# A change to a kernel

A Trainium2 kernel in Tile for eight cores. Each change is traced through the code before it is run; then its result is given, and at the end why.

## The inputs

From the reference program:

~~~python
D_MODEL = 1024
BATCH = 1
SEQ = 4096
DEPTH = 1
MEM_LEN = 256
EPS = 1e-6
LRU_WIDTH = D_MODEL
LRU_HEADS = 8
LRU_HEAD_DIM = LRU_WIDTH // LRU_HEADS
CONV_WIDTH = 4
LRU_C = 8.0
GLA_HEADS = 4
GLA_DV = D_MODEL // 8
GLA_DK = GLA_DV // 2
GLA_V_WIDTH = GLA_HEADS * GLA_DV
GLA_K_WIDTH = GLA_HEADS * GLA_DK
GLA_RANK = 16
GLA_TAU = 16.0
GLA_CHUNK = 64
XA_HEADS = 4
XA_HEAD_DIM = D_MODEL // 8
XA_WIDTH = XA_HEADS * XA_HEAD_DIM
MIX_WIDTH = LRU_WIDTH + GLA_V_WIDTH + XA_WIDTH
IN_SIZES = (LRU_WIDTH, GLA_K_WIDTH, GLA_K_WIDTH, GLA_V_WIDTH, GLA_RANK, XA_WIDTH, MIX_WIDTH)
IN_WIDTH = LRU_WIDTH + 2 * GLA_K_WIDTH + GLA_V_WIDTH + GLA_RANK + XA_WIDTH + MIX_WIDTH
kernel_name = "hybrid_rglru_gla_memxattn_parallel_heads"
_first_inputs = setup_float32
_narrow_inputs = setup_float32
~~~

The reference program's inputs, by name, type and shape, before any split over the cores:

~~~text
x: bfloat16 [1, 4096, 1024]
mem: bfloat16 [1, 256, 1024]
norm_g: bfloat16 [1, 1024]
mem_norm_g: bfloat16 [1, 1024]
w_in: bfloat16 [1, 1024, 4624]
conv_w: bfloat16 [1, 4, 1024]
conv_b: bfloat16 [1, 1024]
lru_w_a: bfloat16 [1, 8, 128, 128]
lru_b_a: bfloat16 [1, 8, 128]
lru_w_i: bfloat16 [1, 8, 128, 128]
lru_b_i: bfloat16 [1, 8, 128]
lru_lambda: bfloat16 [1, 1024]
gla_w_g2: bfloat16 [1, 16, 256]
gla_b_g: bfloat16 [1, 256]
gla_norm_g: bfloat16 [1, 512]
w_mem_kv: bfloat16 [1, 1024, 1024]
w_out: bfloat16 [1, 2048, 1024]
final_norm_g: bfloat16 [1024]
~~~

## The kernel

This version passes the check below.

~~~python
import contextlib
import numpy as np
import concourse.bass as bass
from concourse import mybir
from concourse.libnrt import PhysicalAddress, get_dma_mask_from_physical, logical_to_physical_core_id
ACT = mybir.ActivationFunctionType
ALU = mybir.AluOpType
AX = mybir.AxisListType
F32 = mybir.dt.float32
F32R = mybir.dt.float32r
BF16 = mybir.dt.bfloat16
F16 = mybir.dt.float16
U8 = mybir.dt.uint8
ALL = ("core_a", "core_b", "hbm")
GROUPS = [list(range(8))]
T = 512
NB = 4
EPS = 1e-6
def input_shard_spec():
    return {"x": (None, ALL, None), "w_mem_kv": (None, None, ALL)}
def _tables():
    import ml_dtypes
    ident = np.eye(128, dtype=np.float32)
    j = np.arange(128)[:, None]
    i = np.arange(128)[None, :]
    cm = np.tile((j <= i).astype(np.uint8)[:, None, :], (1, 4, 1)).reshape(128, 512)
    sm = np.ones((128, 512), np.float32)
    sm[:, ::128] = 0.0
    rk = np.zeros((8, 128, 88), np.float32)
    for p in range(8):
        rk[p, :, p] = 1.0
        if p > 0:
            rk[p, :, 8 + p - 1] = 1.0
        rk[p, :, 16:24] = (np.arange(8) < p)
        for r in range(8):
            for r2 in range(8):
                rk[p, :, 24 + r * 8 + r2] = 1.0 if r < r2 < p else 0.0
    return ident.astype(ml_dtypes.bfloat16), ident.astype(np.float16), cm, sm, rk
def kernel(tc, ins, outs):
    nc = tc.nc
    es = contextlib.ExitStack()
    with es:
        E = mybir.EngineType
        es.enter_context(tc.manual_schedule(engines={E.PE, E.Activation, E.DVE}))
        _body(tc, nc, es, ins, outs[0])
def _to_rank0(tc, cc, rec, src):
    for arm in tc.SwitchCoreId([mybir.EngineType.Pool], n=128):
        rank = arm.logical % 8
        group = [logical_to_physical_core_id(arm.logical - rank + r, arm.node_id_4, trn_type="TRN2") for r in range(8)]
        mask = get_dma_mask_from_physical(group[rank], group[0])
        pa = PhysicalAddress.from_phys(group[0])
        w = 1024 // len(cc.sems)
        for n, sem in enumerate(cc.sems):
            cc.remote_dma(rec[:, rank, n * w:(n + 1) * w], src[:, n * w:(n + 1) * w], remote_sem=sem,
                          pid=pa.pnc, routing_id=pa.rid, dma_engine_mask=mask)
        if rank == 0:
            inc = sum(bin(get_dma_mask_from_physical(g, group[0])).count("1") for g in group)
            for n, sem in enumerate(cc.sems):
                cc.wait_inc(sem, inc, acquire=[rec[:, :, n * w:(n + 1) * w]])
def _body(tc, nc, es, ins, out):
    ident_d, identh_d, cm_d, sm_d, rk_d = [nc.inline_tensor(a, name=f"tab{i}") for i, a in enumerate(_tables())]
    cst = es.enter_context(tc.sbuf_pool(name="cst", bufs=1))
    ps = es.enter_context(tc.psum_pool(name="ps", bufs=1))
    wpool = es.enter_context(tc.sbuf_pool(name="wp", bufs=5))
    wk = es.enter_context(tc.sbuf_pool(name="wk", bufs=2))
    lru_cm = tc.sbuf_pool(name="lru", bufs=1)
    lru = lru_cm.__enter__()
    early_cm = tc.sbuf_pool(name="early", bufs=1)
    early = early_cm.__enter__()
    def pt(shape, dt, tag, name):
        return ps.tile(shape, dt, tag=tag, bufs=4, name=name)
    xs = wpool.tile([128, NB, 1024], BF16, tag="w", name="xs")
    xv = ins["x"][0].rearrange("(b p) d -> p b d", p=128)
    for b in range(NB):
        nc.sync.dma_start(out=xs[:, b, :], in_=xv[:, b, :])
    eps_t = cst.tile([128, 1], F32, name="eps_t")
    nc.vector.memset(eps_t[:], EPS)
    warm = cst.tile([128, 1], F32, name="warm")
    nc.scalar.activation(warm[:], eps_t[:], ACT.Sqrt)
    ngr = cst.tile([8, 128], BF16, name="ngr")
    nc.scalar.dma_start(out=ngr[:], in_=ins["norm_g"][:].rearrange("o (k p) -> (o k) p", p=128))
    identh = cst.tile([128, 128], F16, name="identh")
    nc.scalar.dma_start(out=identh[:], in_=identh_d[:])
    ident = cst.tile([128, 128], BF16, name="ident")
    nc.scalar.dma_start(out=ident[:], in_=ident_d[:])
    win = ins["w_in"][0].rearrange("(k p) n -> p k n", p=128)
    def load_w(c0, n, parts=1):
        t = wpool.tile([128, 8, n], BF16, tag="w", name=f"w{c0}")
        s = n // parts
        for i in range(parts):
            nc.sync.dma_start(out=t[:, :, i * s:(i + 1) * s], in_=win[:, :, c0 + i * s:c0 + (i + 1) * s])
        return t
    wu = [load_w(0, 512, 2)]
    memx = wpool.tile([128, 2, 1024], BF16, tag="w", name="memx")
    nc.sync.dma_start(out=memx[:], in_=ins["mem"][0].rearrange("(b p) d -> p b d", p=128))
    wu.append(load_w(512, 512))
    wa = cst.tile([128, 8, 128], BF16, name="wa")
    wi = cst.tile([128, 8, 128], BF16, name="wi")
    nc.sync.dma_start(out=wa[:], in_=ins["lru_w_a"][0].rearrange("h i j -> i h j"))
    nc.sync.dma_start(out=wi[:], in_=ins["lru_w_i"][0].rearrange("h i j -> i h j"))
    wkv = cst.tile([128, 8, 128], BF16, name="wkv")
    nc.sync.dma_start(out=wkv[:], in_=ins["w_mem_kv"][0].rearrange("(k p) n -> p k n", p=128))
    wgl = cst.tile([128, 8, 16], BF16, name="wgl")
    prow = [cst.tile([48, 128], BF16, name=f"prow{i}") for i in range(2)]
    PO = {}
    r0 = 0
    def prm(name, ap, n):
        nonlocal r0
        nc.gpsimd.dma_start(out=prow[r0 // 48][r0 % 48:r0 % 48 + n, :], in_=ap)
        PO[name] = r0
        r0 += n
    prm("mg", ins["mem_norm_g"][:].rearrange("o (k p) -> (o k) p", p=128), 8)
    prm("cb", ins["conv_b"][:].rearrange("o (k p) -> (o k) p", p=128), 8)
    prm("cw", ins["conv_w"][0].rearrange("w (k p) -> (w k) p", p=128), 32)
    prm("ba", ins["lru_b_a"][0], 8)
    prm("bi", ins["lru_b_i"][0], 8)
    prm("lam", ins["lru_lambda"][:].rearrange("o (k p) -> (o k) p", p=128), 8)
    prm("bg", ins["gla_b_g"][:].rearrange("o (k p) -> (o k) p", p=128), 2)
    prm("gn", ins["gla_norm_g"][:].rearrange("o (k p) -> (o k) p", p=128), 4)
    nc.gpsimd.dma_start(out=wgl[:], in_=win[:, :, 2048:2064])
    wg2 = cst.tile([16, 256], BF16, name="wg2")
    nc.gpsimd.dma_start(out=wg2[:], in_=ins["gla_w_g2"][0])
    kdz = cst.tile([128, 4, T], BF16, name="kdz")
    nc.gpsimd.memset(kdz[:], 0.0)
    att = cst.tile([128, 4, T], BF16, name="att")
    nc.gpsimd.memset(att[:], 0.0)
    sm = cst.tile([128, 512], F32, name="sm")
    nc.gpsimd.dma_start(out=sm[:], in_=sm_d[:])
    pid = nc.gpsimd.partition_id()
    rk = cst.tile([128, 88], F32, name="rk")
    nc.gpsimd.dma_start(out=rk[:], in_=rk_d[bass.ds(pid, 1), :, :].rearrange("o p f -> (o p) f"))
    cm = cst.tile([128, 512], U8, name="cm")
    nc.sync.dma_start(out=cm[:], in_=cm_d[:])
    wqk = load_w(1024, 512)
    wv = load_w(1536, 512)
    wgx = load_w(2064, 512)
    fng = cst.tile([128, 1024], BF16, name="fng")
    nc.sync.dma_start(out=fng[:], in_=ins["final_norm_g"][:].partition_broadcast(128))
    ones = cst.tile([128, 1], BF16, name="ones")
    nc.vector.memset(ones[:], 1.0)
    mhalf = cst.tile([128, 16], F32, name="mhalf")
    nc.vector.memset(mhalf[:], -0.5)
    sz = cst.tile([128, 4, 2, 128], BF16, name="sz")
    gam = cst.tile([128, 8], F32, name="gam")
    def rstd_of(ss, n):
        rs = wk.tile([128, 1], F32, tag="rs", bufs=4, name="rs")
        nc.scalar.activation(rs[:], ss, ACT.Sqrt, bias=eps_t[:], scale=1.0 / n)
        rr = wk.tile([128, 1], F32, tag="rr", bufs=8, name="rr")
        nc.vector.reciprocal(rr[:], rs[:])
        return rr
    def sumsq(src):
        junk = early.tile([128, 1024], BF16, tag="junk", bufs=1, name="junk")
        ss = wk.tile([128, 1], F32, tag="ss", bufs=4, name="ss")
        nc.scalar.activation(junk[:], src, ACT.Square, accum_out=ss[:])
        return rstd_of(ss[:], 1024)
    def scaled(src, rr):
        h = early.tile([128, 1024], F16, tag="h", bufs=2, name="h")
        nc.vector.tensor_scalar(h[:], src, rr[:], None, ALU.mult)
        return h
    def h_T(h):
        tp = pt([128, 8, 128], F16, "aux", "tp")
        for k in range(8):
            nc.tensor.transpose(tp[:, k, :], h[:, k * 128:(k + 1) * 128], identh[:])
        return tp
    def g_evac(tp, g, dst):
        g = g.unsqueeze(2).to_broadcast([128, 8, 128])
        nc.vector.tensor_tensor(dst, tp[:], g, ALU.mult)
    hT = cst.tile([128, 8, T], F16, name="hT")
    mT = early.tile([128, 8, 256], F16, name="mT")
    glr = cst.tile([16, T], BF16, name="glr")
    pu = [pt([128, T], F32, "mm", "pu") for _ in range(4)]
    def u_q(b, *ms):
        sl = slice(128 * b, 128 * b + 128)
        for m in ms:
            for k in range(8):
                nc.tensor.matmul(pu[m][:, sl], lhsT=wu[0][:, k, m * 128:(m + 1) * 128], rhs=hT[:, k, sl],
                                 start=(k == 0), stop=(k == 7))
    par = cst.tile([128, 48], F32, name="par")
    srcs = [(xs[:, b, :], gam[:], hT[:, :, b * 128:(b + 1) * 128]) for b in range(NB)]
    srcs += [(memx[:, b, :], par[:, 0:8], mT[:, :, b * 128:(b + 1) * 128]) for b in range(2)]
    tps = {}
    wz = cst.tile([128, T], BF16, name="wz")
    nc.vector.memset(wz[:], 0.0)
    def warm_pe(n):
        for _ in range(n):
            nc.tensor.matmul(pu[3][:], lhsT=wz[:, 0:128], rhs=wz[:], start=True, stop=True)
    par2 = cst.tile([128, 30], F32, name="par2")
    def params(i, dst):
        n = dst.shape[1]
        pp = pt([128, n], F32, "aux", "pp")
        nc.tensor.matmul(pp[:], lhsT=prow[i][0:n, :], rhs=identh[0:n, 0:n], start=True, stop=True)
        nc.vector.tensor_copy(dst[:], pp[:])
    warm_pe(9)
    for b in range(NB):
        h = scaled(srcs[b][0], sumsq(srcs[b][0]))
        if b == 2:
            u_q(0, 0, 1)
        if b == 3:
            u_q(0, 2, 3)
            u_q(1, 0)
        tps[b] = h_T(h)
        if b == 0:
            pn = pt([128, 8], F32, "aux", "pn")
            nc.tensor.matmul(pn[:], lhsT=ngr[:], rhs=identh[0:8, 0:8], start=True, stop=True)
        if b == 1:
            nc.vector.tensor_copy(gam[:], pn[:])
        if b > 0:
            g_evac(tps[b - 1], *srcs[b - 1][1:])
        if b < 2:
            warm_pe(1)
    u_q(1, 1, 2, 3)
    u_q(2, 0, 1, 2, 3)
    g_evac(tps[3], *srcs[3][1:])
    params(0, par)
    for b in (4, 5):
        tps[b] = scaled(srcs[b][0], sumsq(srcs[b][0]))
    def col(name, k=0, n=1):
        i = PO[name] + k
        return par[:, i:i + n] if i < 48 else par2[:, i - 48:i - 48 + n]
    def proj(w, off, n=128):
        p = pt([n, T], F32, "mm", "pmm")
        for k in range(8):
            nc.tensor.matmul(p[:], lhsT=w[:, k, off:off + n], rhs=hT[:, k, :], start=(k == 0), stop=(k == 7))
        return p
    uT = lru.tile([128, 8, 3 + T], BF16, name="uT")
    mlt = uT[:, :, 3:]
    uc = lru.tile([128, 8, T], BF16, tag="uc", name="uc")
    aa = lru.tile([128, 8, T], F32, name="aa")
    bx = lru.tile([128, 8, T], BF16, name="bx")
    sumr = cst.tile([128, 8], F32, name="sumr")
    hs = cst.tile([128, 24], BF16, name="hs")
    tcv = {}
    def uevac(m, p):
        nc.scalar.copy(uT[:, m, 3:], p[:])
        nc.gpsimd.tensor_copy(hs[:, 3 * m:3 * m + 3], uT[:, m, T:T + 3])
        w0 = PO["cw"] + m
        t = lru.tile([128, T], BF16, tag="tcv", bufs=3, name="tcv")
        nc.gpsimd.tensor_scalar(t[:, 3:], uT[:, m, 3:T], par[:, w0:w0 + 1], col("cb", m), ALU.mult, ALU.add)
        tcv[m] = t
    def conv(*ms):
        for kk in range(1, 4):
            for m in ms:
                w0 = PO["cw"] + m
                dst = uc[:, m, 3:] if kk == 3 else tcv[m][:, 3:]
                nc.vector.scalar_tensor_tensor(dst, uT[:, m, 3 + kk:kk + T], par[:, w0 + 8 * kk:w0 + 8 * kk + 1], tcv[m][:, 3:], ALU.mult, ALU.add)
    def gates(m):
        pr = pt([128, T], F32, "aux", "pr")
        nc.tensor.matmul(pr[:, 3:], lhsT=wa[:, m, :], rhs=uc[:, m, 3:], start=True, stop=True)
        pi = pt([128, T], F32, "aux", "pi")
        nc.tensor.matmul(pi[:, 3:], lhsT=wi[:, m, :], rhs=uc[:, m, 3:], start=True, stop=True)
        return pr, pi
    def tanhs(m, g):
        nc.scalar.activation(aa[:, m, 3:], g[0][:, 3:], ACT.Tanh, bias=hb[:, m:m + 1], scale=0.5, accum_out=sumr[:, m:m + 1])
        nc.scalar.activation(bx[:, m, 3:], g[1][:, 3:], ACT.Tanh, bias=hb[:, 8 + m:9 + m], scale=0.5)
    def bx0(m):
        nc.vector.scalar_tensor_tensor(bx[:, m, 3:], bx[:, m, 3:], 1.0, uc[:, m, 3:], ALU.add, ALU.mult)
    def exps(m):
        a2 = lru.tile([128, T], F32, tag="a2", bufs=2, name="a2")
        if m > 4:
            nc.scalar.activation(a2[:, 3:], aa[:, m, 3:], ACT.Exp, bias=cc2[:, m:m + 1], scale=cc2[:, m:m + 1])
        nc.scalar.activation(aa[:, m, 3:], aa[:, m, 3:], ACT.Exp, bias=cc1[:, m:m + 1], scale=cc1[:, m:m + 1])
        if m <= 4:
            nc.gpsimd.tensor_tensor(a2[:, 3:], aa[:, m, 3:], aa[:, m, 3:], ALU.mult)
        nc.gpsimd.tensor_scalar(mlt[:, m, 3:], a2[:, 3:], -0.25, 0.25, ALU.mult, ALU.add)
    spl = lru.tile([128, 2, T], F32, tag="spl", name="spl")
    pg = pt([16, T], F32, "aux", "pg")
    for m in range(4):
        u_q(3, m)
        uevac(m, pu[m])
        if m == 1:
            conv(0, 1)
    for k in range(8):
        nc.tensor.matmul(pg[:], lhsT=wgl[:, k, :], rhs=hT[:, k, :], start=(k == 0), stop=(k == 7))
    nc.scalar.copy(glr[:], pg[:])
    params(1, par2)
    hb = cst.tile([128, 16], F32, name="hb")
    nc.vector.tensor_scalar(hb[:], col("ba", 0, 16), 0.5, None, ALU.mult)
    nbg = cst.tile([128, 2], F32, name="nbg")
    nc.vector.tensor_scalar(nbg[:], col("bg", 0, 2), -1.0, None, ALU.mult)
    for b in (4, 5):
        g_evac(h_T(tps[b]), *srcs[b][1:])
    conv(2, 3)
    splam = cst.tile([128, 8], F32, name="splam")
    nc.scalar.activation(splam[:], col("lam", 0, 8), ACT.Softplus, scale=-1.0)
    cc1 = cst.tile([128, 8], F32, name="cc1")
    cc2 = cst.tile([128, 8], F32, name="cc2")
    nc.vector.tensor_scalar(cc2[:], splam[:], -8.0, None, ALU.mult)
    ccT = cst.tile([128, 8], F32, name="ccT")
    nc.vector.tensor_scalar(cc1[:], splam[:], -4.0, None, ALU.mult)
    nc.vector.tensor_scalar(ccT[:], splam[:], -4.0 * T, None, ALU.mult)
    for t in range(2):
        pl = pt([128, T], F32, "aux", "pl")
        nc.tensor.matmul(pl[:], lhsT=wg2[:, t * 128:(t + 1) * 128], rhs=glr[:], start=True, stop=True)
        nc.scalar.activation(spl[:, t, :], pl[:], ACT.Softplus, bias=nbg[:, t:t + 1], scale=-1.0)
    cum = cst.tile([128, 2, T], F32, name="cum")
    kva = cst.tile([128, 8, 256], F32R, name="kva")
    kvs = cst.tile([128, 256], F32R, name="kvs")
    G = {}
    for m in range(4, 8):
        p = proj(wu[1], (m - 4) * 128)
        uevac(m, p)
        if m == 5:
            kvp = pt([128, 256], F32, "aux", "kvp")
            for k in range(8):
                nc.tensor.matmul(kvp[:], lhsT=wkv[:, k, :], rhs=mT[:, k, :], start=(k == 0), stop=(k == 7))
            nc.scalar.copy(kvs[:], kvp[:])
        G[m - 4] = gates(m - 4)
        if m >= 5:
            tanhs(m - 5, G[m - 5])
        if m % 2:
            conv(m - 1, m)
    with tc.collective(replica_groups=GROUPS, shared_outs=[kva[:]], sems=1) as cc:
        inc = cc.remote_dma_broadcast_einops(kva[:], kvs[:], remote_sem=cc.sems[0], repeat="R p f -> S p R f")
        cc.wait_inc(cc.sems[0], inc, acquire=[kva[:]])
    hr = cst.tile([128, 8, 24], BF16, name="hr")
    with tc.collective(replica_groups=GROUPS, shared_outs=[hr[:]], sems=1) as cc:
        inc = cc.remote_dma_broadcast_einops(hr[:], hs[:], remote_sem=cc.sems[0], repeat="R p f -> S p R f")
        cc.wait_inc(cc.sems[0], inc, acquire=[hr[:]])
    for t in range(2):
        nc.vector.tensor_tensor_scan(cum[:, t, :], sm[:], spl[:, t, :], 0.0, ALU.mult, ALU.add)
    qs = lru.tile([128, 2, T], BF16, tag="qs", name="qs")
    ks = lru.tile([128, 2, T], BF16, tag="ks", name="ks")
    vs = cst.tile([128, 4, 512], BF16, name="vs")
    c4 = cum[:].rearrange("p t (c i) -> p t c i", i=128)
    dm = spl
    sdec = cst.tile([128, 3, 2, 4], F32, name="sdec")
    dml = wk.tile([128, 2, 4], F32, tag="dml", bufs=1, name="dml")
    eq = lru.tile([128, 2, T], BF16, tag="eq", name="eq")
    ek = lru.tile([128, 2, T], BF16, tag="ek", name="ek")
    ld = cst.tile([128, 2], F32, name="ld")
    qd = cst.tile([128, 2, T], BF16, name="qd")
    for i in range(4):
        if i == 0:
            tanhs(3, G[3])
        p = proj(wqk, 128 * i)
        G[4 + i] = gates(4 + i)
        if i < 2:
            nc.vector.tensor_scalar(qs[:, i, :], p[:], 0.125, None, ALU.mult)
        else:
            nc.vector.tensor_copy(ks[:, i - 2, :], p[:])
        tanhs(4 + i, G[4 + i])
        exps(i)
        if i == 0:
            nc.vector.tensor_tensor(dml[:], c4[:, :, :, 63], c4[:, :, :, 127], ALU.subtract)
            nc.vector.tensor_reduce(ld[:], c4[:, :, :, 127], AX.X, ALU.add)
            for t in range(2):
                nc.vector.tensor_tensor(dm[:, t, :].rearrange("p (c i) -> p c i", i=128), c4[:, t],
                                        c4[:, t, :, 63:64].to_broadcast([128, 4, 128]), ALU.subtract)
        if i == 1:
            nc.scalar.activation(sdec[:, 0], c4[:, :, :, 63], ACT.Exp, scale=-1.0 / 16)
            nc.scalar.activation(sdec[:, 1], dml[:], ACT.Exp, scale=1.0 / 16)
            nc.scalar.activation(sdec[:, 2], c4[:, :, :, 127], ACT.Exp, scale=-1.0 / 16)
        if i == 2:
            nc.scalar.activation(ek[:], dm[:], ACT.Exp, scale=1.0 / 16)
            nc.scalar.activation(eq[:], dm[:], ACT.Exp, scale=-1.0 / 16)
    def pv_tile(c):
        p = pt([128, T], F32, "mm", "pv")
        for k in range(8):
            nc.tensor.matmul(p[:], lhsT=hT[:, k, c * 128:(c + 1) * 128], rhs=wv[:, k, :], start=(k == 0), stop=(k == 7))
        nc.scalar.copy(vs[:, c, :], p[:])
    for t in range(2):
        for hh in range(2):
            sl = slice(64 * hh, 64 * hh + 64)
            nc.vector.tensor_tensor(kdz[sl, 2 * t + hh, :], ks[sl, t, :], ek[sl, t, :], ALU.mult)
    for t in range(2):
        nc.vector.tensor_tensor(qd[:, t, :], qs[:, t, :], eq[:, t, :], ALU.mult)
    pv_tile(0)
    exps(4)
    hsel = wk.tile([128, 24, 8], F32, tag="hsel", bufs=1, name="hsel")
    nc.vector.tensor_tensor(hsel[:], hr[:].rearrange("p r f -> p f r"),
                            rk[:, 8:16].unsqueeze(1).to_broadcast([128, 24, 8]), ALU.mult)
    halo = wk.tile([128, 24], F32, tag="halo", bufs=1, name="halo")
    nc.vector.tensor_reduce(halo[:], hsel[:], AX.X, ALU.add)
    nc.vector.tensor_copy(uT[:, :, 0:3], halo[:].rearrange("p (m c) -> p m c", c=3))
    ct = wk.tile([128, 2, 8, 3], F32, tag="ct", bufs=1, name="ct")
    def wcol(name, k=0, n=8):
        return col(name, k, n).unsqueeze(2).to_broadcast([128, n, 3])
    for kk in range(4):
        nc.vector.tensor_tensor(ct[:, 1], uT[:, :, kk:kk + 3], wcol("cw", 8 * kk), ALU.mult)
        nc.vector.tensor_tensor(ct[:, 0] if kk < 3 else uc[:, :, 0:3], ct[:, 1], wcol("cb") if kk == 0 else ct[:, 0], ALU.add)
    pv_tile(1)
    exps(5)
    pv_tile(2)
    exps(6)
    ph = pt([128, 2, 8, 3], F32, "aux", "ph")
    for m in range(8):
        nc.tensor.matmul(ph[:, 0, m, :], lhsT=wa[:, m, :], rhs=uc[:, m, 0:3], start=True, stop=True)
        nc.tensor.matmul(ph[:, 1, m, :], lhsT=wi[:, m, :], rhs=uc[:, m, 0:3], start=True, stop=True)
    nc.vector.scalar_tensor_tensor(ct[:].rearrange("p a m c -> p (a m) c"), ph[:].rearrange("p a m c -> p (a m) c"), 0.5,
                                   hb[:].unsqueeze(2).to_broadcast([128, 16, 3]), ALU.mult, ALU.add)
    exps(7)
    for m in range(8):
        bx0(m)
    nc.scalar.activation(ct[:, 0], ct[:, 0], ACT.Tanh)
    nc.scalar.activation(bx[:, :, 0:3], ct[:, 1], ACT.Tanh)
    pv_tile(3)
    qx = cst.tile([128, 4, T], F32R, name="qx")
    def qx_tile(h):
        p = proj(wgx, h * 128)
        nc.scalar.copy(qx[:, h, :], p[:])
    krT = cst.tile([128, 2, 4, 128], BF16, name="krT")
    for t in range(2):
        tp = pt([128, 4, 128], F32, "aux", "ktp")
        for c in range(4):
            for hh in range(2):
                nc.tensor.matmul(tp[:, c, :], lhsT=kdz[:, 2 * t + hh, c * 128:(c + 1) * 128], rhs=ident[:], start=(hh == 0), stop=(hh == 1))
        nc.scalar.copy(krT[:, t], tp[:])
    ae = cst.tile([128, 8, 2], F32, name="ae")
    sr3 = wk.tile([128, 8], F32, tag="sr3", bufs=1, name="sr3")
    nc.vector.tensor_reduce(sr3[:], ct[:, 0], AX.X, ALU.add)
    nc.vector.tensor_tensor(sumr[:], sumr[:], sr3[:], ALU.add)
    apre = wk.tile([128, 8], F32, tag="apre", bufs=1, name="apre")
    nc.vector.tensor_tensor(apre[:], sumr[:], cc1[:], ALU.mult)
    nc.vector.tensor_tensor(apre[:], apre[:], ccT[:], ALU.add)
    nc.scalar.activation(ae[:, :, 0], apre[:], ACT.Exp)
    nc.vector.scalar_tensor_tensor(ct[:, 0], ct[:, 0], 1.0, cc1[:].unsqueeze(2).to_broadcast([128, 8, 3]), ALU.add, ALU.mult)
    nc.scalar.activation(aa[:, :, 0:3], ct[:, 0], ACT.Exp)
    nc.scalar.activation(ct[:, 1], ct[:, 0], ACT.Exp, scale=2.0)
    nc.vector.tensor_scalar(mlt[:, :, 0:3], ct[:, 1], -0.25, 0.25, ALU.mult, ALU.add)
    nc.vector.scalar_tensor_tensor(bx[:, :, 0:3], bx[:, :, 0:3], 1.0, uc[:, :, 0:3], ALU.add, ALU.mult)
    early_cm.__exit__(None, None, None)
    kv = cst.tile([128, 4, 2, 128], BF16, name="kv")
    st = cst.tile([128, 2, 128], F32, name="st")
    gs = cst.tile([128, 130], F32, name="gs")
    gr = cst.tile([128, 8, 130], F32, name="gr")
    ar = cst.tile([128, 9, 16], F32, name="ar")
    nc.gpsimd.memset(ar[:, 0, :], 0.0)
    for h in range(4):
        if h == 2:
            qx_tile(0)
        pa = pt([128, T], F32, "aux", "pa")
        for c in range(4):
            cs = slice(c * 128, c * 128 + 128)
            nc.tensor.matmul(pa[:, cs], lhsT=kdz[:, h, cs], rhs=qd[:, h // 2, cs], start=True, stop=True)
        nc.vector.copy_predicated(att[:, h, :], cm[:], pa[:])
    def sqrt_m(m):
        nc.scalar.activation(mlt[:, m, :], mlt[:, m, :], ACT.Sqrt)
    def lscan(m):
        nc.vector.tensor_tensor(bx[:, m, :], bx[:, m, :], mlt[:, m, :], ALU.mult)
        hj = lru.tile([128, T], F32, tag="a2", bufs=2, name="hj")
        nc.vector.tensor_tensor_scan(hj[:], aa[:, m, :], bx[:, m, :], 0.0, ALU.mult, ALU.add)
        return hj
    def lscans(*ms):
        prev = None
        for m in ms:
            hj = lscan(m)
            if prev is not None:
                nc.vector.tensor_copy(ae[:, m - 1, 1:2], prev[:, T - 1:T])
            prev = hj
        nc.vector.tensor_copy(ae[:, m, 1:2], prev[:, T - 1:T])
    def chunk_kv(c):
        pk = pt([128, 2, 256], F32, "aux", "pk")
        for t in range(2):
            nc.tensor.matmul(pk[:, t, :], lhsT=krT[:, t, c, :], rhs=vs[:, c, t * 256:(t + 1) * 256], start=True, stop=True)
        for t in range(2):
            for hh in range(2):
                sl = slice(64 * hh, 64 * hh + 64)
                nc.scalar.activation(kv[sl, c, t, :], pk[sl, t, hh * 128:(hh + 1) * 128], ACT.Copy, scale=sdec[sl, 1, t, c:c + 1])
    vb = lru.tile([128, 4, 256], BF16, tag="qs", name="vb")
    nc.gpsimd.tensor_copy(vb[:], kva[:, 4:8, :])
    sqrt_m(0)
    sqrt_m(1)
    chunk_kv(0)
    chunk_kv(1)
    sqrt_m(2)
    sqrt_m(3)
    qx_tile(1)
    chunk_kv(2)
    chunk_kv(3)
    for m in range(4, 8):
        sqrt_m(m)
    lscans(0, 1, 2, 3)
    for c in range(1, 4):
        for t in range(2):
            nc.vector.scalar_tensor_tensor(st[:, t, :], kv[:, 0, t, :] if c == 1 else st[:, t, :], sdec[:, 2, t, c:c + 1], kv[:, c, t, :], ALU.mult, ALU.add)
    nc.vector.tensor_copy(gs[:, 0:128].bitcast(BF16), st[:].rearrange("p t v -> p (t v)"))
    nc.vector.tensor_copy(gs[:, 128:130], ld[:])
    with tc.collective(replica_groups=GROUPS, shared_outs=[gr[:]], sems=1) as cc:
        inc = cc.remote_dma_broadcast_einops(gr[:], gs[:], remote_sem=cc.sems[0], repeat="R p f -> S p R f")
        cc.wait_inc(cc.sems[0], inc, acquire=[gr[:]])
    qx_tile(2)
    qx_tile(3)
    vmm = cst.tile([128, 2, 4, 128], BF16, name="vmm")
    pvt = pt([128, 2, 4, 128], BF16, "aux", "pvt")
    for h in range(4):
        for mb in range(2):
            nc.tensor.transpose(pvt[:, mb, h, :], vb[:, h, mb * 128:(mb + 1) * 128], ident[:])
    nc.scalar.copy(vmm[:], pvt[:])
    sg = cst.tile([128, 16, T], BF16, name="sg")
    wg = {i: load_w(2576 + 512 * i, 512) for i in (2, 3, 0, 1)}
    def gproj(m):
        return proj(wg[m // 4], (m % 4) * 128)
    def silu(m, p):
        nc.scalar.activation(sg[:, m, :], p[:], ACT.Silu)
    for m in (8, 9, 10, 11):
        silu(m, gproj(m))
    lscans(4, 5, 6)
    ldr = wk.tile([128, 2, 8], F32, tag="ldr", bufs=1, name="ldr")
    nc.vector.tensor_copy(ldr[:].rearrange("p t r -> p r t"), gr[:, :, 128:130])
    wl = wk.tile([128, 2, 8, 8], F32, tag="wl", bufs=1, name="wl")
    for t in range(2):
        nc.vector.tensor_tensor(wl[:, t], rk[:, 24:88].rearrange("p (r s) -> p r s", s=8),
                                ldr[:, t, :].unsqueeze(1).to_broadcast([128, 8, 8]), ALU.mult)
    wr = wk.tile([128, 2, 8], F32, tag="wr", bufs=1, name="wr")
    nc.vector.tensor_reduce(wr[:], wl[:], AX.X, ALU.add)
    nc.scalar.activation(wr[:], wr[:], ACT.Exp, scale=-1.0 / 16)
    lscans(7)
    with tc.collective(replica_groups=GROUPS, shared_outs=[ar[:, 1:9, :]], sems=1) as cc:
        inc = cc.remote_dma_broadcast_einops(ar[:, 1:9, :], ae[:].rearrange("p m e -> p (m e)"), remote_sem=cc.sems[0], repeat="R p f -> S p R f")
        cc.wait_inc(cc.sems[0], inc, acquire=[ar[:, 1:9, :]])
    sc = 128 ** -0.5
    pes = []
    def xa_scores(b):
        pe4 = late.tile([128, 4, 256], BF16, tag="pe", bufs=2, name="pe4") if b else lru.tile([128, 4, 256], BF16, tag="eq", name="pe4")
        nm = wk.tile([128, 4], F32, tag="nm", bufs=2, name="nm")
        nmx = wk.tile([128, 4], F32, tag="nmx", bufs=2, name="nmx")
        sums = wk.tile([128, 4], F32, tag="sums", bufs=2, name="sums")
        rsm = wk.tile([128, 4], F32, tag="rsm", bufs=2, name="rsm")
        pscrs = []
        for hp in range(2):
            pscr = pt([128, 2, 256], F32, "aux", "pscr")
            for i in range(2):
                nc.tensor.matmul(pscr[:, i, :], lhsT=qx[:, 2 * hp + i, b * 128:(b + 1) * 128], rhs=kva[:, 2 * hp + i, :], start=True, stop=True)
            nc.vector.tensor_reduce(nm[:, 2 * hp:2 * hp + 2], pscr[:], AX.X, ALU.max)
            nc.vector.tensor_scalar(nmx[:, 2 * hp:2 * hp + 2], nm[:, 2 * hp:2 * hp + 2], -sc, None, ALU.mult)
            pscrs.append(pscr)
        for h in range(4):
            nc.scalar.activation(pe4[:, h, :], pscrs[h // 2][:, h % 2, :], ACT.Exp, bias=nmx[:, h:h + 1], scale=sc, accum_out=sums[:, h:h + 1])
        yield
        for hp in range(2):
            nc.vector.reciprocal(rsm[:, 2 * hp:2 * hp + 2], sums[:, 2 * hp:2 * hp + 2])
            for h in (2 * hp, 2 * hp + 1):
                nc.vector.tensor_scalar(pe4[:, h, :], pe4[:, h, :], rsm[:, h:h + 1], None, ALU.mult)
        pes.append(pe4)
    def xa_T(b):
        ptT = pt([128, 4, 2, 128], BF16, "aux", "ptT")
        for h in range(4):
            for mb in range(2):
                nc.tensor.transpose(ptT[:, h, mb, :], pes[b][:, h, mb * 128:(mb + 1) * 128], ident[:])
        pT = late.tile([128, 4, 2, 128], BF16, tag="pT", bufs=2, name="pT") if b else lru.tile([128, 4, 2, 128], BF16, tag="ek", name="pT")
        nc.scalar.copy(pT[:], ptT[:])
        return pT
    def xa_pv(b, pT):
        pxo = pt([128, 4, 128], F32, "aux", "pxo")
        for h in range(4):
            for mb in range(2):
                nc.tensor.matmul(pxo[:, h, :], lhsT=vmm[:, mb, h, :], rhs=pT[:, h, mb, :], start=(mb == 0), stop=(mb == 1))
        bs = slice(b * 128, b * 128 + 128)
        nc.vector.tensor_tensor(sg[:, 12:16, bs], pxo[:], sg[:, 12:16, bs], ALU.mult)
    xa0 = xa_scores(0)
    next(xa0)
    nc.vector.tensor_tensor(wr[:], wr[:], rk[:, 16:24].unsqueeze(1).to_broadcast([128, 2, 8]), ALU.mult)
    s_c = lru.tile([128, 4, 2, 128], F32, tag="spl", name="s_c")
    for r in range(7):
        for t in range(2):
            g = gr[:, r, t * 64:(t + 1) * 64].bitcast(BF16)
            if r == 0:
                nc.vector.tensor_scalar(s_c[:, 0, t, :], g, wr[:, t, 0:1], None, ALU.mult)
            else:
                nc.vector.scalar_tensor_tensor(s_c[:, 0, t, :], g, wr[:, t, r:r + 1], s_c[:, 0, t, :], ALU.mult, ALU.add)
    for _ in xa0:
        pass
    for c in range(4):
        for t in range(2):
            nc.gpsimd.tensor_scalar(sz[:, c, t, :], s_c[:, c, t, :], sdec[:, 0, t, c:c + 1], None, ALU.mult)
            if c < 3:
                nc.vector.scalar_tensor_tensor(s_c[:, c + 1, t, :], s_c[:, c, t, :], sdec[:, 2, t, c:c + 1], kv[:, c, t, :], ALU.mult, ALU.add)
    for m in (12, 13, 14, 15):
        silu(m, gproj(m))
    arv = ar[:, 0:8, :].rearrange("p r (m e) -> p m r e", e=2)
    sA = wk.tile([128, 8, 8], F32, tag="sA", bufs=1, name="sA")
    sE = wk.tile([128, 8, 8], F32, tag="sE", bufs=1, name="sE")
    nc.vector.tensor_copy(sA[:], arv[:, :, :, 0])
    nc.vector.tensor_copy(sE[:], arv[:, :, :, 1])
    sH = wk.tile([128, 8, 8], F32, tag="sH", bufs=1, name="sH")
    nc.vector.tensor_tensor_scan(sH[:].rearrange("p m r -> p (m r)"), sA[:].rearrange("p m r -> p (m r)"),
                                 sE[:].rearrange("p m r -> p (m r)"), 0.0, ALU.mult, ALU.add)
    nc.vector.tensor_tensor(sH[:], sH[:], rk[:, 0:8].unsqueeze(1).to_broadcast([128, 8, 8]), ALU.mult)
    h0 = cst.tile([128, 8], F32, name="h0")
    nc.vector.tensor_reduce(h0[:], sH[:], AX.X, ALU.add)
    def rescan(m):
        hh_ = lru.tile([128, T], BF16, tag="hh", bufs=2, name="hh_")
        nc.vector.tensor_tensor_scan(hh_[:], aa[:, m, :], bx[:, m, :], h0[:, m:m + 1], ALU.mult, ALU.add)
        nc.gpsimd.tensor_tensor(sg[:, m, :], hh_[:], sg[:, m, :], ALU.mult)
    osb = lru.tile([128, 4, T], BF16, tag="spl", name="osb")
    osq = lru.tile([128, 8, T], BF16, tag="uc", name="osq")
    pss = pt([128, 4, 4], F32, "aux", "pss")
    def gla_out(h):
        po = pt([128, T], F32, "aux", "po")
        hl = slice(64 * (h % 2), 64 * (h % 2) + 64)
        for c in range(4):
            cs = slice(c * 128, c * 128 + 128)
            nc.tensor.matmul(po[:, cs], lhsT=sz[hl, c, h // 2, :], rhs=qd[hl, h // 2, cs], start=(c == 0), stop=False)
        for c in range(4):
            cs = slice(c * 128, c * 128 + 128)
            nc.tensor.matmul(po[:, cs], lhsT=vs[:, c, h * 128:(h + 1) * 128], rhs=att[:, h, cs], start=False, stop=(c == 3))
        nc.scalar.activation(osq[:, h], po[:], ACT.Square, scale=128 ** -0.5)
        nc.vector.scalar_tensor_tensor(osb[:, h], po[:], col("gn", h), sg[:, 8 + h, :], ALU.mult, ALU.mult)
    def pss_mm(h):
        for c in range(4):
            nc.tensor.matmul(pss[:, h, c:c + 1], lhsT=osq[:, h, c * 128:(c + 1) * 128], rhs=ones[:], start=True, stop=True)
    def gla_norm(h):
        pb = pt([128, T], F32, "aux", "pb")
        for c in range(4):
            nc.tensor.matmul(pb[:, c * 128:(c + 1) * 128], lhsT=rsb[:, 4 * h + c:4 * h + c + 1].to_broadcast([128, 128]), rhs=ident[:], start=True, stop=True)
        nc.vector.tensor_tensor(sg[:, 8 + h, :], osb[:, h], pb[:], ALU.mult)
    silu(0, gproj(0))
    pT = xa_T(0)
    rescan(0)
    silu(1, gproj(1))
    xa_pv(0, pT)
    rescan(1)
    for h in range(3):
        gla_out(h)
    silu(2, gproj(2))
    gla_out(3)
    rescan(2)
    silu(3, gproj(3))
    for h in range(4):
        pss_mm(h)
    ms = wk.tile([128, 16], F32, tag="ms", bufs=1, name="ms")
    nc.vector.tensor_scalar(ms[:], pss[:].rearrange("p h c -> p (h c)"), EPS, None, ALU.add)
    rst = wk.tile([128, 16], F32, tag="rst", bufs=1, name="rst")
    nc.gpsimd.tensor_tensor(rst[:], ms[:], mhalf[:], ALU.pow)
    rsb = wk.tile([128, 16], BF16, tag="rsb", bufs=1, name="rsb")
    nc.gpsimd.tensor_copy(rsb[:], rst[:])
    rescan(3)
    silu(4, gproj(4))
    rescan(4)
    silu(5, gproj(5))
    rescan(5)
    silu(6, gproj(6))
    for h in range(4):
        gla_norm(h)
    rescan(6)
    silu(7, gproj(7))
    rescan(7)
    wo = []
    wov = ins["w_out"][0].rearrange("(k p) n -> p k n", p=128)
    for i in (2, 3, 0, 1):
        w = wpool.tile([128, 4, 1024], BF16, tag="w", name=f"wo{i}")
        nc.sync.dma_start(out=w[:], in_=wov[:, 4 * i:4 * i + 4, :])
        wo.append(w)
    KO = list(range(8, 16)) + list(range(8))
    def op_mm(p, b, ns, k0, k1, first=True):
        bs = slice(b * 128, b * 128 + 128)
        for k in range(k0, k1):
            nc.tensor.matmul(p[:], lhsT=sg[:, KO[k], bs], rhs=wo[k // 4][:, k % 4, ns], start=(k == 0 and first), stop=(k == 15))
    lru_cm.__exit__(None, None, None)
    late = es.enter_context(tc.sbuf_pool(name="late", bufs=1, reuse_waits="tile"))
    xr = late.tile([128, NB, 1024], BF16, name="xr")
    nc.sync.dma_start(out=xr[:], in_=xv)
    ov = out[0].rearrange("(r b p) d -> b p r d", r=8, p=128)
    for b in range(NB):
        z = late.tile([128, 1024], F32, tag="z", bufs=2, name="z")
        zf = late.tile([128, 1024], F32, tag="zf", bufs=2, name="zf")
        zo = late.tile([128, 1024], BF16, tag="zo", bufs=2, name="zo")
        rec = late.tile([128, 8, 1024], BF16, tag="rec", bufs=2, name="rec")
        sz2 = wk.tile([128, 3], F32, tag="sz2", bufs=2, name="sz2")
        more = b < NB - 1
        ssz = wk.tile([128, 1], F32, tag="ssz", bufs=2, name="ssz")
        rr = wk.tile([128, 1], F32, tag="rr", bufs=8, name="rr")
        def znorm(i, src, ns):
            jk = late.tile([128, 512], BF16, tag="jk", bufs=2, name="jk")
            nc.scalar.activation(jk[:, 0:ns.stop - ns.start], src, ACT.Square, scale=1.0 / 32, accum_out=sz2[:, i:i + 1])
            nc.vector.tensor_tensor(zf[:, ns], src, fng[:, ns], ALU.mult)
        if more:
            for n in range(2):
                ns = slice(n * 512, (n + 1) * 512)
                pz = pt([128, T], F32, "mm", "pz")
                if n == 0:
                    op_mm(pz, b, ns, 0, 6)
                    for _ in xa_scores(b + 1):
                        pass
                    op_mm(pz, b, ns, 6, 16)
                else:
                    op_mm(pz, b, ns, 0, 8)
                    pT = xa_T(b + 1)
                    op_mm(pz, b, ns, 8, 14)
                    xa_pv(b + 1, pT)
                    op_mm(pz, b, ns, 14, 16)
                nc.vector.tensor_tensor(z[:, ns], pz[:], xr[:, b, ns], ALU.add)
                znorm(n, z[:, ns], ns)
            nc.vector.tensor_scalar(ssz[:], sz2[:, 0:1], sz2[:, 1:2], EPS, ALU.add, ALU.add)
        else:
            for n, ns in enumerate((slice(0, 512), slice(512, 768), slice(768, 1024))):
                pz = pt([128, ns.stop - ns.start], F32, "mm", "pz")
                nc.tensor.matmul(pz[:], lhsT=ident[:], rhs=xr[:, b, ns], start=True, stop=False)
                op_mm(pz, b, ns, 0, 16, False)
                znorm(n, pz[:], ns)
                if n == 1:
                    nc.vector.tensor_scalar(sz2[:, 0:1], sz2[:, 0:1], sz2[:, 1:2], EPS, ALU.add, ALU.add)
            nc.vector.tensor_tensor(ssz[:], sz2[:, 0:1], sz2[:, 2:3], ALU.add)
        nc.gpsimd.tensor_tensor(rr[:], ssz[:], mhalf[:, 0:1], ALU.pow)
        w = 512 if more else 256
        for i in range(1024 // w):
            ns = slice(i * w, i * w + w)
            if ns.start == 512:
                nc.scalar.activation(zo[:, ns], zf[:, ns], ACT.Copy, scale=rr[:])
            else:
                nc.vector.tensor_scalar(zo[:, ns], zf[:, ns], rr[:], None, ALU.mult)
        with tc.collective(replica_groups=GROUPS, shared_outs=[rec[:]], sems=1024 // w, alternate_barrier_sems=True) as cc:
            _to_rank0(tc, cc, rec, zo)
        for arm in tc.SwitchCoreId([mybir.EngineType.SP], n=128):
            if arm.logical % 8 == 0:
                for i in range(1024 // w):
                    ns = slice(i * w, i * w + w)
                    nc.sync.dma_start(out=ov[b][:, :, ns], in_=rec[:, :, ns])
~~~

## The check

Each version is built for the chip and then run in the instruction-level simulator with its race detector on. The run must end, and the outputs must be finite and agree with the reference within bounds. A version can fail by a data race, a semaphore race, a deadlock, NaN or inf, wrong values, a read of memory that it has not written, or a refusal by the build. The simulator fills memory that was never written with NaN and refuses most reads of bytes that still belong to an earlier tile. Tile gives a tile its slot at its first write; tiles of one tag take their slots in the order in which the code first writes them, while other ready work may be reordered; a deadlock over slots is found when the kernel is built. The race detector takes semaphore waits and drains, with what follows from them, as order. Queue order serves between TensorE's matmuls and transposes, except in the row-tile case below; on another engine it does not order a compute instruction's write after an earlier compute instruction's read, whatever the distance. It also counts as data races, when nothing orders them, two engines on one PSUM bank and 32-partition quadrant, reads included; two matmuls from different row tiles of one tiling mode into one bank and quadrant; and two Pool instructions in which different Q7 cores both read or both write the same 16 partitions, the cores being counted from each operand's start partition. A wait on an engine's compute instruction covers its earlier compute instructions. Most reads of SBUF or PSUM bytes last written under another tensor's name are refused, padding included.

## Change 1, to the kernel above

~~~diff
--- before.py
+++ after.py
@@ -71,8 +71,13 @@
         return ps.tile(shape, dt, tag=tag, bufs=4, name=name)
     xs = wpool.tile([128, NB, 1024], BF16, tag="w", name="xs")
     xv = ins["x"][0].rearrange("(b p) d -> p b d", p=128)
+    win = ins["w_in"][0].rearrange("(k p) n -> p k n", p=128)
+    wu = [wpool.tile([128, 8, 512], BF16, tag="w", name="w0")]
     for b in range(NB):
+        if b == 3:
+            nc.sync.dma_start(out=wu[0][:, :, 0:256], in_=win[:, :, 0:256])
         nc.sync.dma_start(out=xs[:, b, :], in_=xv[:, b, :])
+    nc.sync.dma_start(out=wu[0][:, :, 256:512], in_=win[:, :, 256:512])
     eps_t = cst.tile([128, 1], F32, name="eps_t")
     nc.vector.memset(eps_t[:], EPS)
     warm = cst.tile([128, 1], F32, name="warm")
@@ -83,14 +88,12 @@
     nc.scalar.dma_start(out=identh[:], in_=identh_d[:])
     ident = cst.tile([128, 128], BF16, name="ident")
     nc.scalar.dma_start(out=ident[:], in_=ident_d[:])
-    win = ins["w_in"][0].rearrange("(k p) n -> p k n", p=128)
     def load_w(c0, n, parts=1):
         t = wpool.tile([128, 8, n], BF16, tag="w", name=f"w{c0}")
         s = n // parts
         for i in range(parts):
             nc.sync.dma_start(out=t[:, :, i * s:(i + 1) * s], in_=win[:, :, c0 + i * s:c0 + (i + 1) * s])
         return t
-    wu = [load_w(0, 512, 2)]
     memx = wpool.tile([128, 2, 1024], BF16, tag="w", name="memx")
     nc.sync.dma_start(out=memx[:], in_=ins["mem"][0].rearrange("(b p) d -> p b d", p=128))
     wu.append(load_w(512, 512))
@@ -112,12 +115,12 @@
     prm("mg", ins["mem_norm_g"][:].rearrange("o (k p) -> (o k) p", p=128), 8)
     prm("cb", ins["conv_b"][:].rearrange("o (k p) -> (o k) p", p=128), 8)
     prm("cw", ins["conv_w"][0].rearrange("w (k p) -> (w k) p", p=128), 32)
+    nc.gpsimd.dma_start(out=wgl[:], in_=win[:, :, 2048:2064])
     prm("ba", ins["lru_b_a"][0], 8)
     prm("bi", ins["lru_b_i"][0], 8)
     prm("lam", ins["lru_lambda"][:].rearrange("o (k p) -> (o k) p", p=128), 8)
     prm("bg", ins["gla_b_g"][:].rearrange("o (k p) -> (o k) p", p=128), 2)
     prm("gn", ins["gla_norm_g"][:].rearrange("o (k p) -> (o k) p", p=128), 4)
-    nc.gpsimd.dma_start(out=wgl[:], in_=win[:, :, 2048:2064])
     wg2 = cst.tile([16, 256], BF16, name="wg2")
     nc.gpsimd.dma_start(out=wg2[:], in_=ins["gla_w_g2"][0])
     kdz = cst.tile([128, 4, T], BF16, name="kdz")
@@ -145,15 +148,15 @@
     def rstd_of(ss, n):
         rs = wk.tile([128, 1], F32, tag="rs", bufs=4, name="rs")
         nc.scalar.activation(rs[:], ss, ACT.Sqrt, bias=eps_t[:], scale=1.0 / n)
-        rr = wk.tile([128, 1], F32, tag="rr", bufs=8, name="rr")
-        nc.vector.reciprocal(rr[:], rs[:])
-        return rr
+        return rs
     def sumsq(src):
         junk = early.tile([128, 1024], BF16, tag="junk", bufs=1, name="junk")
         ss = wk.tile([128, 1], F32, tag="ss", bufs=4, name="ss")
         nc.scalar.activation(junk[:], src, ACT.Square, accum_out=ss[:])
         return rstd_of(ss[:], 1024)
-    def scaled(src, rr):
+    def scaled(src, rs):
+        rr = wk.tile([128, 1], F32, tag="rr", bufs=8, name="rr")
+        nc.vector.reciprocal(rr[:], rs[:])
         h = early.tile([128, 1024], F16, tag="h", bufs=2, name="h")
         nc.vector.tensor_scalar(h[:], src, rr[:], None, ALU.mult)
         return h
@@ -191,23 +194,25 @@
         nc.tensor.matmul(pp[:], lhsT=prow[i][0:n, :], rhs=identh[0:n, 0:n], start=True, stop=True)
         nc.vector.tensor_copy(dst[:], pp[:])
     warm_pe(9)
-    for b in range(NB):
-        h = scaled(srcs[b][0], sumsq(srcs[b][0]))
-        if b == 2:
-            u_q(0, 0, 1)
-        if b == 3:
-            u_q(0, 2, 3)
-            u_q(1, 0)
-        tps[b] = h_T(h)
-        if b == 0:
-            pn = pt([128, 8], F32, "aux", "pn")
-            nc.tensor.matmul(pn[:], lhsT=ngr[:], rhs=identh[0:8, 0:8], start=True, stop=True)
-        if b == 1:
-            nc.vector.tensor_copy(gam[:], pn[:])
-        if b > 0:
-            g_evac(tps[b - 1], *srcs[b - 1][1:])
-        if b < 2:
-            warm_pe(1)
+    pn = pt([128, 8], F32, "aux", "pn")
+    nc.tensor.matmul(pn[:], lhsT=ngr[:], rhs=identh[0:8, 0:8], start=True, stop=True)
+    rrs = [sumsq(srcs[b][0]) for b in range(NB)]
+    h = scaled(srcs[0][0], rrs[0])
+    tps[0] = h_T(h)
+    nc.vector.tensor_copy(gam[:], pn[:])
+    g_evac(tps[0], *srcs[0][1:])
+    h1 = scaled(srcs[1][0], rrs[1])
+    warm_pe(2)
+    u_q(0, 0, 1)
+    tps[1] = h_T(h1)
+    h2 = scaled(srcs[2][0], rrs[2])
+    tps[2] = h_T(h2)
+    g_evac(tps[1], *srcs[1][1:])
+    u_q(0, 2, 3)
+    u_q(1, 0)
+    h3 = scaled(srcs[3][0], rrs[3])
+    tps[3] = h_T(h3)
+    g_evac(tps[2], *srcs[2][1:])
     u_q(1, 1, 2, 3)
     u_q(2, 0, 1, 2, 3)
     g_evac(tps[3], *srcs[3][1:])
@@ -263,15 +268,17 @@
             nc.gpsimd.tensor_tensor(a2[:, 3:], aa[:, m, 3:], aa[:, m, 3:], ALU.mult)
         nc.gpsimd.tensor_scalar(mlt[:, m, 3:], a2[:, 3:], -0.25, 0.25, ALU.mult, ALU.add)
     spl = lru.tile([128, 2, T], F32, tag="spl", name="spl")
-    pg = pt([16, T], F32, "aux", "pg")
     for m in range(4):
         u_q(3, m)
         uevac(m, pu[m])
         if m == 1:
             conv(0, 1)
-    for k in range(8):
-        nc.tensor.matmul(pg[:], lhsT=wgl[:, k, :], rhs=hT[:, k, :], start=(k == 0), stop=(k == 7))
-    nc.scalar.copy(glr[:], pg[:])
+    pg = pt([128, NB, 16], F32, "aux", "pg")
+    for c in range(NB):
+        for k in range(8):
+            nc.tensor.matmul(pg[:, c, :], lhsT=hT[:, k, c * 128:(c + 1) * 128], rhs=wgl[:, k, :], start=(k == 0), stop=(k == 7))
+    glt = early.tile([128, NB, 16], BF16, name="glt")
+    nc.scalar.copy(glt[:], pg[:])
     params(1, par2)
     hb = cst.tile([128, 16], F32, name="hb")
     nc.vector.tensor_scalar(hb[:], col("ba", 0, 16), 0.5, None, ALU.mult)
@@ -279,6 +286,10 @@
     nc.vector.tensor_scalar(nbg[:], col("bg", 0, 2), -1.0, None, ALU.mult)
     for b in (4, 5):
         g_evac(h_T(tps[b]), *srcs[b][1:])
+    pgt = pt([16, T], BF16, "aux", "pgt")
+    for c in range(NB):
+        nc.tensor.transpose(pgt[:, c * 128:(c + 1) * 128], glt[:, c, :], ident[:])
+    nc.scalar.copy(glr[:], pgt[:])
     conv(2, 3)
     splam = cst.tile([128, 8], F32, name="splam")
     nc.scalar.activation(splam[:], col("lam", 0, 8), ACT.Softplus, scale=-1.0)
@@ -403,7 +414,8 @@
         tp = pt([128, 4, 128], F32, "aux", "ktp")
         for c in range(4):
             for hh in range(2):
-                nc.tensor.matmul(tp[:, c, :], lhsT=kdz[:, 2 * t + hh, c * 128:(c + 1) * 128], rhs=ident[:], start=(hh == 0), stop=(hh == 1))
+                sl = slice(64 * hh, 64 * hh + 64)
+                nc.tensor.matmul(tp[:, c, sl], lhsT=kdz[sl, 2 * t + hh, c * 128:(c + 1) * 128], rhs=ident[sl, sl], start=True, stop=True)
         nc.scalar.copy(krT[:, t], tp[:])
     ae = cst.tile([128, 8, 2], F32, name="ae")
     sr3 = wk.tile([128, 8], F32, tag="sr3", bufs=1, name="sr3")
~~~

### Trace

1. The hunks in order.
 - a: `win` and the `w0` tile move up; `wu[0]` is loaded in two halves around xs block 3 (wpool tag "w", 5 slots).
 - b: the old `win` and `wu` lines go.
 - c: the `wgl` load moves ahead of `prm("ba", ...)` on the gpsimd queue.
 - d: the reciprocal and `rr` move from `rstd_of` into `scaled`.
 - e: the NB loop is unrolled; `pn` (aux) is written first, four `sumsq` run up front, and the u_q, h_T and g_evac calls are reordered.
 - f: `pg` becomes [128, 4, 16] with hT as the stationary operand; new SBUF tile `glt` (early).
 - g: new PSUM tile `pgt` [16, 512] BF16, four transposes, then the copy into `glr`.
 - h: the `ktp` matmuls become 64-row slices writing 64-column slices, each with start and stop true.

2. Hunks a and b. First writes in tag "w" are xs, w0, memx, w512, then wqk (w1024): five tiles for five slots, the same order as before. The halves cover columns 0:256 and 256:512. u_q(0,0,1) reads columns 0:256 and u_q(0,2,3) reads 256:512; both are written under the name w0 first. `win` is defined before its first use. This closes.

3. Hunk c. `wgl` is a whole-tile load read only by the `pg` matmuls, and Tile places that wait. The prow row offsets come from `r0`, which the moved line does not touch. This closes.

4. Hunk d. Do four early `sumsq` calls exhaust a tag? `ss` and `rs` have 4 buffers each, and exactly four of each are written. The fifth `rs` (memx block 0) needs the first released by the reciprocal in `scaled(srcs[0][0], rrs[0])`, which DVE issues long before. `junk` has one buffer, written only by ACT and read by nobody. No cycle.

5. Hunk e, tag "h" with two slots. h takes slot 0 and h1 slot 1. h2 needs h_T(h), already earlier on PE. h3 needs h_T(h1), and PE reaches that after u_q(0,0,1), which needs g_evac(tps[0]) on DVE. DVE order is: scale 0, gam, evac 0, scale 1, scale 2, evac 1, scale 3, evac 2. PE order is: pn, T0, warm, u_q 0, T1, T2, u_q 0, u_q(1,0), T3. Each wait points backward: u_q(1,0) needs evac 1, evac 1 needs T1, and T3 needs scale 3, which follows evac 1. There is no cycle.

6. Hunk e, aux banks (4). pn, tp0, tp1 and tp2 take the four. tp3 takes pn's, freed by the gam copy; `pp` of params(0) takes tp0's, freed by evac 0. gam is written before the first g_evac reads it. `warm_pe(2)` overwrites pu[3] before any u_q uses that tile. u_q groups in one pu bank run one after another, so each first_mm clears bits only of closed groups. This closes.

7. Hunk f. `pg[:, c, :]` takes K=128, M=128, N=16: lhsT hT [128,128], rhs wgl [128,16]. The F16-with-BF16 pairing is the one `pv_tile` uses. Four groups share one bank (256 bytes used), each finishing k=7 before the next starts, all on full 128 rows. The result is tokens by rank, and `glt` holds it in BF16, the same rounding that `glr` applied before.

8. Does `glt` fit in SBUF? Summed with 32-byte padding, cst is 91552, wpool 40960, wk about 3616, lru 62528 and early 10240: 208896. With 128 more for glt, 209024. Against about 208 KiB, about 3,800 bytes remain. The late pool replaces lru and early and is not changed. It closes.

9. Hunk g. The transposes have in [128,16], out [16,128], BF16 both, with `ident` BF16. The Trainium skill (PSUM) says a 2-byte transpose writes two slots at a time as aligned words; 128 contiguous elements starting at 256-byte multiples are right. pgt is 1024 bytes, one bank. Aux order is pg, pp, tp4, tp5, pgt; pgt needs pg's bank, freed by the copy to glt, which precedes it on ACT. `glr` is then read by the `pl` matmuls later. `glt` is last read well before `early_cm.__exit__`. This closes.

10. Hunk h, values. kdz[:, 2t+hh] is nonzero only on rows `sl`, because the memset zeroes the rest and the tensor_tensor writes only `kdz[sl, ...]`. Dropping the zero half is exact: column j in sl receives kdz[j, token], the other columns are written by the other hh. For t=0, c=0: hh=0 writes tp[:, 0, 0:64] and hh=1 writes tp[:, 0, 64:128]. The second start clears bits and not data, so no value is lost. Both operands of each matmul start at the same partition, 0 or 64, so the operands are legal.

11. Hunk h, PE rows. With `lhsT=kdz[sl, ...]`, hh=0 contracts partitions 0..63 and hh=1 contracts 64..127. These are different row tiles, at 0 and 64, of one tiling mode: 64 rows by 128 columns. Output partitions are 0..127 in both, so all four quadrants are written. tp is [128,4,128] F32, 2048 bytes, exactly one bank. Does anything order the two writes? Tile gives two TensorE instructions queue order only.

12. The Trainium skill (PSUM) states that different row tiles are not able to access the same bank at the same time, and that software must synchronise them; two such writes into one bank and quadrant raise the collision error. The skill's TensorE page has matmuls of distinct row groups running concurrently. Different columns of the bank are no defence, since the unit is bank by quadrant.

13. First trip: c=0, hh=0 at row 0, then hh=1 at row 64, adjacent on the queue with no wait between. Middle: c=2, hh=0 follows c=1, hh=1, again a row change. Last: c=3, hh=0 then hh=1. Each t has eight matmuls alternating row tiles into one bank. The replaced lines read all 128 rows, so only one row tile existed. The suspicion does not close.

14. Is `gla_out` the same pattern, which would make the rule moot? For one h its slice `hl` is fixed, so the four sz matmuls share one row tile, and the next four use full 128 rows, another mode. Different h use different po tiles. It offers no counterexample.

15. Weighing. Slots, space, names, values and shapes all hold in hunks a to g. The `ktp` pair at rows 0 and 64 into one bank and quadrant, unordered, stands on every schedule, because PE follows program order here. The build has no printed reason to refuse it; values alone would be right. The forecast is a data race, found at the first `ktp` tile.

Verdict before the run: it fails with a data race (chance of passing: 4 in 100).

### Result

The version failed with a data race.

~~~text
concourse.bass_interp.WorkerRaceCondition: Worker process crashed during simulation: 1 (exit code 1), 2 (exit code 1), 3 (exit code 1), 4 (exit code 1), 5 (exit code 1), 6 (exit code 1), 8 (exit code 1)
Worker 1 raised bass_rust.PsumBankConflict: PSUM bank conflict (core 0): PE WRITE(ktp_866) and the earlier PE WRITE(ktp_866) both use PSUM bank 6, partitions 0-31, and nothing orders them: the earlier instruction is PE instruction #730 and engine PE is only synchronized with PE instructions through #628. PSUM collision: two Tensor Engine matmuls from different row tiles (stationary operands at SBUF partitions 0 and 64, tiling mode 64x128) write the same PSUM bank quadrant (partitions 0-127 and 0-127) without ordering. The PE array runs different row tiles of one tiling mode concurrently; on tr [cut]
Prior Instruction I-867 :  PE Matmult out=[dt.float32@ktp_866_set:[[512, 128], [1, 64]]] in=[dt.bfloat16@ident_130_set:[[128, 64], [1, 64]], dt.bfloat16@kdz_156_set:[[2048, 64], [1, 128]]] start_tensor_calc=True stop_tensor_calc=True tile_size=(64, 128) tile_position=(0, 0) ldweights=False  layer=timed_kernel
Current Instruction I-868 :  PE Matmult out=[dt.float32@ktp_866_set+64:[[512, 128], [1, 64]]] in=[dt.bfloat16@ident_130_set+8256:[[128, 64], [1, 64]], dt.bfloat16@kdz_156_set+131584:[[2048, 64], [1, 128]]] start_tensor_calc=True stop_tensor_calc=True tile_size=(64, 128) tile_position=(64, 0) ldweights=False  layer=timed_kernel
Prior Instruction Traceback:
File "kernel.py", line 45, in kernel
_body(tc, nc, es, ins, outs[0])
File "kernel.py", line 418, in _body
nc.tensor.matmul(tp[:, c, sl], lhsT=kdz[sl, 2 * t + hh, c * 128:(c + 1) * 128], rhs=ident[sl, sl], start=True, stop=True)
~~~

## Trying a fix

Steps 11 and 13 found it: `ktp_866`, bank 6, takes I-867 (hh=0, `tile_position=(0, 0)`) and I-868 (hh=1, `(64, 0)`), the latter at `ident` offset 8256 = 64 * 128 + 64. Contracting all 128 rows leaves one row tile and keeps the 64-column outputs.

~~~diff
--- before.py
+++ after.py
@@ -416,5 +416,5 @@
             for hh in range(2):
                 sl = slice(64 * hh, 64 * hh + 64)
-                nc.tensor.matmul(tp[:, c, sl], lhsT=kdz[sl, 2 * t + hh, c * 128:(c + 1) * 128], rhs=ident[sl, sl], start=True, stop=True)
+                nc.tensor.matmul(tp[:, c, sl], lhsT=kdz[:, 2 * t + hh, c * 128:(c + 1) * 128], rhs=ident[:, sl], start=True, stop=True)
         nc.scalar.copy(krT[:, t], tp[:])
     ae = cst.tile([128, 8, 2], F32, name="ae")
~~~

Both operands start at partition 0 and span 128 rows, so queue order serves. The rows of `kdz` outside `sl` are zero, and `ident[:, sl]` picks the same 64 columns, so values hold; the second start clears bits, not data. No slot or byte is added. What remains is a fault later in the run, hidden by the early stop, yet nothing after `ktp` was changed and hunks a to g ran before it. Chance of passing: 93 in 100.

The patched version passed the check.

The pass confirms that one 128-row tile per write removes the race, and that values, slots and waits hold to the end; the patched version was not run on a chip. The patch cures the fault. It gives up the 64-row contraction of hunk h and any overlap of the two row tiles, and keeps the 64-column outputs. No other place needs mending. Hunks a to g were tested only together.

## Why change 1 failed

The deciding rule is in the Trainium skill's PSUM page: different row tiles of one tiling mode must not write one bank and quadrant without ordering. Before the change every `ktp` matmul contracted all 128 rows, so queue order was enough. A chip would be harmed too: the page reports error 1004 for such writes at 4 or more fp32 columns per matmul, and these write 64; this kernel was not run there.

The trace in hindsight. Steps 11 to 13 decided it.

Step 8 holds on a recount of its list: "cst is 91552, wpool 40960, wk about 3616, lru 62528 and early 10240: 208896". wpool's five slots of 8192 bytes are 40960, and early's 2048 + 4096 + 4096 are 10240. The lru tiles alone (uT 8240, uc 8192, aa 16384, bx 8192, tcv 3072, a2 4096, spl 4096, qs, ks, eq, ek 2048 each, hh 2048) come to 62512, or 62528 with padding, which agrees. The cst tiles, each padded to 32 bytes, come to 91552, and the wk tags to 3616. The listed five sum to 208896, as stated.

The first run stopped at the race and so left hunks f and g untested on values. The patched version keeps both and passed, which bears out steps 7 and 9 for the check's inputs.

To carry over. When a matmul's contraction is cut into partition slices that make different row tiles of one tiling mode, check that no two of those tiles write the same PSUM bank and 32-partition quadrant unless something beyond queue order, such as a semaphore wait, orders the writes. A bank for each row tile is the simple way; disjoint columns of one bank do not separate them.
